# A change to a kernel

A Trainium2 kernel in Tile. Each change is traced through the code before it is run; then its result is given, and at the end why.

## The inputs

From the reference program:

~~~python
D_MODEL = 1024
BATCH = 1
SEQ = 256
DEPTH = 2
GRID_W = 64
CTX_LEN = 256
HEAD_DIM = 64
ROPE_BASE = 10000.0
Q_BLOCK = 128
NORM_EPS = 1e-6
LN_EPS = 1e-5
CONV_CH = D_MODEL // 2
CONV_WIDTH = 31
GQA_HEADS = (D_MODEL // 2) // HEAD_DIM
GQA_KV_HEADS = GQA_HEADS // 4
GQA_GROUP = GQA_HEADS // GQA_KV_HEADS
GQA_Q_W = GQA_HEADS * HEAD_DIM
GQA_KV_W = GQA_KV_HEADS * HEAD_DIM
EVEN_IN = 2 * CONV_CH + GQA_Q_W + 2 * GQA_KV_W
EVEN_MIX = CONV_CH + GQA_Q_W
DIFF_HEADS = D_MODEL // (2 * HEAD_DIM)
DIFF_V_DIM = 2 * HEAD_DIM
DIFF_QK_W = DIFF_HEADS * 2 * HEAD_DIM
ODD_IN = 3 * DIFF_QK_W
FFN_DIM = (7 * D_MODEL) // 2
N_EXPERTS = 8
TOP_K = 2
N_EVEN = (DEPTH + 1) // 2
N_ODD = DEPTH // 2
kernel_name = 'hybrid_conv_gqa_diffattn_moe_dit'
_drawn_inputs = setup_inputs
def setup_inputs(seed: int = 0) -> dict:
    key = jax.random.key(seed)
    ks = iter(jax.random.split(key, 32))
    f32 = jnp.float32
    D, F = D_MODEL, FFN_DIM
    def nrm(shape, scale):
        return jax.random.normal(next(ks), shape, f32) * scale
    def gain(shape):
        return 1.0 + nrm(shape, 0.02)
    return {
        'x': nrm((BATCH, SEQ, D), 1.0),
        'c': nrm((BATCH, D), 1.0),
        'ctx': nrm((BATCH, CTX_LEN, D), 1.0),
        'c_ctx': nrm((D,), 1.0),
        'ada_w': nrm((DEPTH, D, 6 * D), 0.5 * D ** -0.5),
        'ada_b': nrm((DEPTH, 6 * D), 0.02),
        'norm1_g': gain((DEPTH, D)),
        'norm2_g': gain((DEPTH, D)),
        'ev_w_in': nrm((N_EVEN, D, EVEN_IN), D ** -0.5),
        'ev_conv_w': nrm((N_EVEN, CONV_WIDTH, CONV_CH), CONV_WIDTH ** -0.5),
        'ev_ln_g': gain((N_EVEN, CONV_CH)),
        'ev_ln_b': nrm((N_EVEN, CONV_CH), 0.02),
        'ev_q_norm_g': gain((N_EVEN, HEAD_DIM)),
        'ev_k_norm_g': gain((N_EVEN, HEAD_DIM)),
        'ev_w_out': nrm((N_EVEN, EVEN_MIX, D), EVEN_MIX ** -0.5),
        'ev_ffn_wg': nrm((N_EVEN, D, F), D ** -0.5),
        'ev_ffn_wu': nrm((N_EVEN, D, F), D ** -0.5),
        'ev_ffn_wd': nrm((N_EVEN, F, D), F ** -0.5),
        'od_w_in': nrm((N_ODD, D, ODD_IN), D ** -0.5),
        'od_lam': nrm((N_ODD, 4, HEAD_DIM), 0.1),
        'od_subln_g': gain((N_ODD, DIFF_V_DIM)),
        'od_w_out': nrm((N_ODD, DIFF_HEADS * DIFF_V_DIM, D), (DIFF_HEADS * DIFF_V_DIM) ** -0.5),
        'od_router_w': nrm((N_ODD, D, N_EXPERTS), D ** -0.5),
        'od_moe_wg': nrm((N_ODD, N_EXPERTS, D, F), D ** -0.5),
        'od_moe_wu': nrm((N_ODD, N_EXPERTS, D, F), D ** -0.5),
        'od_moe_wd': nrm((N_ODD, N_EXPERTS, F, D), F ** -0.5),
        'final_norm_g': gain((D,)),
    }
def setup_inputs(seed=0):
    import zlib
    import numpy as np
    out = dict(_drawn_inputs(seed))
    spreads = {}
    factors = {'norm1_g': 5.401,
     'norm2_g': 3.923,
     'ev_ln_g': 8.0,
     'ev_ln_b': 8.0,
     'ev_q_norm_g': 8.0,
     'ev_k_norm_g': 8.0,
     'od_lam': 3.533,
     'od_subln_g': 8.0,
     'final_norm_g': 2.783}
    for name, (base, spread) in spreads.items():
        noise = np.random.default_rng([zlib.crc32(name.encode()), seed]).standard_normal(out[name].shape)
        drawn = base * np.exp(spread * noise) if base else spread * noise
        out[name] = __import__('jax').numpy.asarray(drawn.astype(out[name].dtype))
    for name, factor in factors.items():
        out[name] = (out[name] * factor).astype(out[name].dtype)
    return out
~~~

## The kernel

This version passes the check below. Parts that the changes do not touch are left out, as marked.

~~~python
import math
from contextlib import ExitStack
import numpy as np
import concourse.bass as bass
import concourse.tile as tile
from concourse import mybir
from concourse.masks import make_identity
F32 = mybir.dt.float32
F32R = mybir.dt.float32r
I32 = mybir.dt.int32
AF = mybir.ActivationFunctionType
OP = mybir.AluOpType
# ... lines 13 to 17 left out
class Stream:
    def __init__(self, nc, pool, source, order, raw):
# ... lines 20 to 23 left out
        self.tiles, self.left, self.parts = {}, {}, {}
        self.free = [(f"whi{i}", f"wlo{i}") for i in range(4)]
        self.home = set(self.free)
        self.slot = {}
        self.pending = []
        if order is not None:
# ... lines 30 to 32 left out
    def start(self):
        if self.order is not None:
# ... lines 35 to 41 left out
    def more_raw(self, slots):
        self.rawfree += slots
        self.start()
    def load(self, key):
        t = self.rawfree.pop(0)
        src = self.source(key)
        self.nc.sync.dma_start(t.rearrange("p (a b) -> p a b", a=src.shape[1]), src)
        self.tiles[key] = t
        self.left[key] = 2
    def pump(self):
        while self.next_dma < len(self.dmas):
# ... lines 53 to 56 left out
    def used(self, key, n=1):
        self.left[key] -= n
        if self.left[key] == 0:
            self.rawfree.append(self.tiles[key])
        if self.order is not None:
            self.pump()
    def raw(self, key):
        self.log.append(("n", key))
        if self.order is None and key not in self.tiles:
# ... lines 66 to 68 left out
    def split(self, key, half):
# ... lines 70 to 72 left out
        tags = self.free.pop(0)
        hi = self.pool.tile([128, 1024], F32R, name="whi", tag=tags[0], bufs=1)
        lo = self.pool.tile([128, 1024], F32R, name="wlo", tag=tags[1], bufs=1)
        self.nc.scalar.copy(hi, src)
        self.parts[key, half] = (hi, lo)
        self.slot[key, half] = tags
        self.pending.append((key, src, hi, lo))
    def low(self):
        while self.pending:
            key, src, hi, lo = self.pending.pop(0)
            self.nc.vector.tensor_tensor(lo, src, hi.bitcast(F32), op=OP.subtract)
            self.used(key)
    def step(self, n=1):
        if self.order is None:
            return
        self.low()
        while n > 0 and self.free and self.next_split < len(self.splits):
            key, half = self.splits[self.next_split]
            if key not in self.tiles:
                return
            self.split(key, half)
            self.next_split += 1
            n -= 1
    def get(self, key, half):
        self.log.append(("s", key, half))
        if self.order is None:
# ... lines 99 to 102 left out
        else:
            while (key, half) not in self.parts:
# ... lines 105 to 109 left out
        if any(r[2] is self.parts[key, half][0] for r in self.pending):
            self.low()
        return self.parts[key, half]
    def done(self, key, *halves):
        for h in halves:
            self.parts.pop((key, h))
            tags = self.slot.pop((key, h))
            if tags in self.home:
                self.free.append(tags)
def build(nc, tc, a, out, order, dbg=None, stop=None):
    ctx = ExitStack()
    pool = ctx.enter_context(tc.tile_pool(name="sb", bufs=1))
    psum = ctx.enter_context(tc.tile_pool(name="ps", bufs=1, space=bass.MemoryType.PSUM))
    ctx.enter_context(tc.manual_schedule())
    def T(shape, name, dt=F32, tag=None, bufs=1):
        return pool.tile(shape, dt, name=name, tag=tag or name, bufs=bufs)
    PB = {"mm": 4, "tr": 2, "av": 1, "ad": 1}
    def PS(tag, shape=None):
        t = psum.tile([128, 512], F32, name=tag, tag=tag, bufs=PB[tag])
        return t
    def W(name="w", n=512):
        t = pool.tile([128, 640], F32, name=name, tag="w", bufs=3)
        return t[:, :n]
# ... lines 133 to 140 left out
    def parts(hi, lo, src):
        nc.scalar.copy(hi, src)
        nc.vector.tensor_tensor(lo, src, hi.bitcast(F32), op=OP.subtract)
    kview = lambda ap, n: ap.rearrange("(k p) n -> p k n", p=128)
    def source(key):
        kind = key[0]
        if kind == "ada":
# ... lines 148 to 164 left out
        if kind == "odin":
            c0 = key[1] * 1024 + key[2] * 256
            return a["od_w_in"][0][:, c0:c0 + 256].rearrange("(k p) n -> p k n", p=128)
# ... lines 168 to 174 left out
    ws = Stream(nc, pool, source, order, raws)
    cst = T([128, 272], "cst")
    rows = W("rows", 128)[0:24]
    prm = W("prm", 128)
# ... lines 179 to 197 left out
    cwn = T([31, 512], "cwn", tag="cA", )
# ... lines 199 to 224 left out
    zero = W("zero")
# ... lines 226 to 239 left out
    def ada(l, m, native):
        t = T([128, 8, 2], f"mod{l}{m}")
        for cb in range(4):
            key = ("ada", l, m * 4 + cb)
            if cb % 2 == 0:
                ps = PS("ad")
            o = ps[:, (cb % 2) * 256:(cb % 2) * 256 + 256]
            if native:
                r = ws.raw(key).rearrange("p (k n) -> p k n", k=8)
                for k in range(8):
                    mm(o[0:2], s32[:, k, :], r[:, k, :], start=k == 0, stop=k == 7)
                    if k == 3:
                        yield
                ws.used(key, 2)
            else:
                for h in range(2):
                    un = [x.rearrange("p (k n) -> p k n", k=4) for x in ws.get(key, h)]
                    for k in range(4):
                        for q in range(2):
                            mm(o, s4[:, h * 4 + k, :], un[q][:, k, :], start=h == 0 and k == 0 and q == 0,
                               stop=h == 1 and k == 3 and q == 1)
                    ws.done(key, h)
                    ws.step()
                    if h == 0:
                        yield
            if cb % 2 == 0:
                yield
                continue
            nr = 2 if native else 4
            row = W("row")
            nc.scalar.copy(row[0:nr], ps[0:nr])
            yield
            ps = PS("ad")
            for j in range(4):
                tr(ps[:, j * nr:(j + 1) * nr], row[0:nr, j * 128:(j + 1) * 128])
            j0 = (cb // 2) * 4
            b0 = l * 48 + m * 8 + j0
            bias = prmT[:, b0:b0 + 4].unsqueeze(2).to_broadcast([128, 4, 2])
            if native:
                nc.vector.tensor_tensor(t[:, j0:j0 + 4], ps[:, 0:8].rearrange("p (j s) -> p j s", j=4), bias, op=OP.add)
            else:
                nc.vector.tensor_reduce(t[:, j0:j0 + 4], ps[:, 0:16].rearrange("p (j h s) -> p j s h", j=4, h=2),
                                        op=OP.add, axis=AX.X)
                nc.vector.tensor_tensor(t[:, j0:j0 + 4], t[:, j0:j0 + 4], bias, op=OP.add)
            yield
        mod[l, m] = t
    def run(g, n=10 ** 9):
        for _ in range(n):
            try:
                next(g)
            except StopIteration:
                return False
        return True
    def norm_cols(l, which):
        g = prmT[:, 96 + 16 * which + 8 * l:96 + 16 * which + 8 * l + 8].unsqueeze(2).to_broadcast([128, 8, 2])
        A = T([128, 8, 2], f"nA{l}{which}")
        nc.vector.scalar_tensor_tensor(A, mod[l, 1 + 3 * which], 1.0, g, op0=OP.add, op1=OP.mult)
        return A, mod[l, 3 * which]
    def gates(l, m, ns, g):
        for s in range(ns):
            for h in range(2):
                p = PS("tr")
# ... lines 302 to 308 stand in the diff
        nc.vector.tensor_scalar(v, src, scale, eps, op0=OP.mult, op1=OP.add)
        r = SM(n, "r")
        nc.gpsimd.tensor_tensor(r, v, mhalf[:, :n], op=OP.pow)
        return r
    def rms_rows(ts, xn):
        for i, t in enumerate(ts):
            ss = SM(1, "ss")
            nc.scalar.activation(xn[i], X[t], AF.Square, accum_out=ss)
            r = powm(ss, 1, 1.0 / D, 1e-6)
            nc.vector.tensor_scalar(xn[i], X[t], r, None, op0=OP.mult)
            yield
# ... lines 320 to 326 stand in the diff
        for k in range(8):
# ... lines 328 to 334 stand in the diff
                                        op1=OP.add)
            yield k, h
            if hi is not None:
                if prev is not None:
                    parts(hi[:, k - 1, :], lo[:, k - 1, :], prev)
                prev = h
        if hi is not None:
            parts(hi[:, 7, :], lo[:, 7, :], prev)
    def new_h(name):
        return (T([128, 8, 512], name + "hi", F32R, tag="hThi"), T([128, 8, 512], name + "lo", F32R, tag="hTlo"))
    xn = xn_tiles(4)
    run(ada(0, 1, False))
    a00, rr = ada(0, 0, False), rms_rows(range(4), xn)
    for i in range(100):
        more = run(a00, 2)
        if i >= 1:
            run(rr, 1)
        if not more:
            break
    run(rr)
    hT = new_h("hT")
    for _ in norm_T(xn, norm_cols(0, 0), *hT):
        ws.step()
    dump("hT0", hT[0].bitcast(F32))
    if stop == "norm1":
        ctx.close()
        return ws
    ypad = T([128, 4, 2, 286], "ypad", tag="cA")
    for j in range(4):
        nc.gpsimd.memset(ypad[:, j, :, 0:15], 0.0)
        nc.gpsimd.memset(ypad[:, j, :, 271:286], 0.0)
    def ag(col, banks):
        for i in range(4):
# ... lines 368 to 374 left out
            ws.step()
    ba = [PS("mm") for _ in range(4)]
    ag(0, ba)
    for j in range(4):
        nc.scalar.copy(ypad[:, j, :, 15:271], ba[j].rearrange("p (s n) -> p s n", s=2))
    bg = [PS("tr"), PS("tr"), PS("av"), PS("ad")]
    ag(1, bg)
    for j in range(4):
        sg = W("sg")
        nc.scalar.activation(sg, bg[j], AF.Sigmoid)
        y = ypad[:, j, :, 15:271]
        nc.vector.tensor_tensor(y, y, sg.rearrange("p (s n) -> p s n", s=2), op=OP.mult)
    dump("ypad", ypad)
    cacc = T([128, 4, 2, 256], "cacc", tag="cB")
    NP = 20
    cpool = {}
    def conv_v():
        for j in range(4):
            nc.vector.tensor_scalar(cacc[:, j], ypad[:, j, :, 0:256], cw[:, j, 0:1], None, op0=OP.mult)
            yield
            for w in range(1, 31 - NP):
                nc.vector.scalar_tensor_tensor(cacc[:, j], ypad[:, j, :, w:w + 256], cw[:, j, w:w + 1], cacc[:, j],
                                               op0=OP.mult, op1=OP.add)
                yield
            while (j, "done") not in cpool:
                run(convp, 1)
            nc.vector.tensor_tensor(cacc[:, j], cacc[:, j], cpool[j].rearrange("p (s n) -> p s n", s=2), op=OP.add)
            yield
    def conv_p():
# ... lines 404 to 415 left out
        for i, (j, w) in enumerate(todo):
            if i + 1 < len(todo):
                product(i + 1)
            if w > 31 - NP:
                nc.gpsimd.tensor_tensor(cpool[j], cpool[j], prod.pop(i), op=OP.add)
# ... lines 421 to 427 left out
    for i, g in enumerate((gq, gk)):
        for t in range(2):
            nc.gpsimd.tensor_tensor(CG[:, i, t], ropc[:, 0, t], g, op=OP.mult)
# ... lines 431 to 433 left out
            for h in range(2):
                nc.gpsimd.tensor_tensor(ov[:, :, h, :], sv[:, :, h, :], gv[:, :, 1 - h, :], op=OP.mult)
    def rope(o, x, cos, sin, nh, tmp):
        x3 = x.rearrange("p (h d) -> p h d", d=64)
        o3 = o.rearrange("p (h d) -> p h d", d=64)
        t5 = tmp.rearrange("p (h x f i) -> p h x f i", h=nh, x=2, f=2)
        x5 = x.rearrange("p (h x f i) -> p h x f i", h=nh, x=2, f=2)
        s4_ = sin.rearrange("p (x f i) -> p x f i", x=2, f=2)
        for f in range(2):
            sb = s4_[:, :, f, :].unsqueeze(1).to_broadcast([128, nh, 2, 16])
            nc.vector.tensor_tensor(t5[:, :, :, f, :], x5[:, :, :, 1 - f, :], sb, op=OP.mult)
        nc.vector.tensor_tensor(o3, x3, cos.unsqueeze(1).to_broadcast([128, nh, 64]), op=OP.mult)
        nc.vector.tensor_tensor(o, o, tmp, op=OP.add)
# ... lines 447 to 457 left out
    def rope_or_gain(t, i, nh, src, r, dst, tmp):
        n = nh * 64
        xq = W("qn", n)
        nc.vector.tensor_tensor(heads(xq), heads(src), r.unsqueeze(2).to_broadcast([128, nh, 64]), op=OP.mult)
        if t < 2:
            rope(dst, xq, CG[:, i, t], SG[:, i, t], nh, tmp)
        else:
            nc.vector.tensor_tensor(heads(dst), heads(xq), (gq, gk)[i].unsqueeze(1).to_broadcast([128, nh, 64]),
                                    op=OP.mult)
# ... lines 467 to 486 left out
    def q_evac(t):
        sq = W("sq")
# ... lines 489 to 503 left out
    ws.step()
    kv_proj(1)
    krs[0] = kv_evac(0)
    kv_proj(2)
    ws.step()
    krs[1] = kv_evac(1)
    kv_proj(3)
    ws.done(("win", 3, 0), 0, 1)
    bq = [PS("mm") for _ in range(4)]
    un = [[t.rearrange("p (k n) -> p k n", k=2) for t in ws.get(("win", 2, i // 2), i % 2)] for i in range(4)]
    krs[2] = kv_evac(2)
    krs[3] = kv_evac(3)
    for t in range(4):
        for k in range(8):
            mm3(bq[t], [x[:, k, t * 128:(t + 1) * 128] for x in hT], [x[:, k % 2, :] for x in un[k // 2]],
                k == 0, k == 7)
        qrs[t] = q_evac(t) if t < 3 else None
        if t < 2:
            for i in (2 * t, 2 * t + 1):
                kv_T(i, krs.pop(i), PS("av"))
        else:
            q_T(t - 2, qrs.pop(t - 2), PS("tr"))
        run(convp, 3)
    for i in range(4):
        ws.done(("win", 2, i // 2), i % 2)
    def q_last():
        qrs[3] = q_evac(3)
        yield
        q_T(2, qrs.pop(2), PS("tr"))
        yield
        yield
        yield
        q_T(3, qrs.pop(3), PS("tr"))
        yield
# ... lines 538 to 544 stand in the diff
                n -= 1
            else:
                fillers.pop(0)
    def row_max(sc):
        mx = SM(1, "mx")
        nc.vector.tensor_reduce(mx, sc, op=OP.max, axis=AX.X)
        nm = SM(1, "nm")
        nc.vector.tensor_scalar(nm, mx, -0.125, None, op0=OP.mult)
        return nm
    def row_exp(sc, nm):
        pt = pool.tile([128, 512], F32, name="p", tag="p", bufs=4)[:, :sc.shape[1]]
        sm = SM(1, "sum")
        nc.scalar.activation(pt, sc, AF.Exp, bias=nm, scale=0.125, accum_out=sm)
        return pt, sm
    units = [(t, h) for t in range(4) for h in range(8)]
    def ev_A(i):
        t, h = units[i]
        g, rs = h // 4, slice((h % 2) * 64, (h % 2) * 64 + 64)
        nk = 512 if t < 2 else 256
        sc = PS("mm")[:, :nk]
        q = [qT[q][g][rs, (h // 2) % 2, t * 128:(t + 1) * 128] for q in range(2)]
        k = [kT[q][rs, g, 512 - nk:512] for q in range(2)]
        mm3(sc, q, k, True, True)
        st[i] = (sc, row_max(sc))
    def ev_exp(i):
        st[i] = row_exp(*st[i])
    def ev_B(i):
        pt, sm = st[i]
        r = SM(1, "rc")
        nc.vector.reciprocal(r, sm)
        nc.vector.tensor_scalar(pt, pt, r, None, op0=OP.mult)
    def ev_C(i):
        pt, _ = st.pop(i)
# ... lines 578 to 584 left out
        hi, lo = [x[:, 0:nk // 128, s * 128:(s + 1) * 128] for x in st["t", u]]
        src = p[:, :nk].rearrange("p (b n) -> p b n", n=128)
        nc.scalar.copy(hi, src)
        return lambda: nc.vector.tensor_tensor(lo, src, hi.bitcast(F32), op=OP.subtract)
    av = {}
    def ev_D(u):
        t, h = units[2 * u]
        j = h // 2
        hl = st.pop(("t", u))
        nb = 4 if t < 2 else 2
        if j % 2 == 0:
            av[0] = PS("av")
        o = av[0][:, (j % 2) * 256:(j % 2) * 256 + 256]
# ... lines 598 to 601 left out
        if j % 2 == 1:
            for s in range(2):
                rs = slice(s * 64, s * 64 + 64)
                src = av[0].rearrange("p (j s n) -> p s j n", j=2, s=2)[rs, s]
# ... lines 606 to 608 left out
    def conv_ln():
        yn[0] = T([128, 4, 512], "yn", tag="cA")
        for t in range(4):
# ... lines 612 to 619 left out
            nc.vector.tensor_scalar(yn[0][:, t], p, mv[:, 0:1], r, op0=OP.subtract, op1=OP.mult)
            yield
    def conv_silu():
        for j in range(4):
# ... lines 624 to 626 left out
            cs = W("cs")
# ... lines 628 to 631 left out
    n = len(units)
    for i in range(3):
        ev_A(i)
        ev_exp(i)
        run(qlast, 1)
        fill(1)
    ev_B(0)
    ev_B(1)
    for i in range(n + 2):
        if i + 3 < n:
            ev_A(i + 3)
        run(qlast, 1)
        low = ev_C(i) if i < n else None
        if i + 3 < n:
            ev_exp(i + 3)
        if i + 2 < n:
            ev_B(i + 2)
        ws.low()
        run(convg, 2)
        if low:
            low()
        run(convp, 3)
        if i >= 3 and i % 2 == 1:
            ev_D((i - 3) // 2)
        fill(1)
        if i >= 20:
            run(convg)
            run(lng, 1)
        ws.step()
    dump("qT", qT[0][0].bitcast(F32))
    dump("kT", kT[0].bitcast(F32))
# ... lines 663 to 677 stand in the diff
            un = [t.rearrange("p (k n) -> p k n", k=2) for t in ws.get(("wout", 0, half_, kk // 2), kk % 2)]
            for t in range(4):
                for kt in range(2):
                    k = kk * 2 + kt
                    mm3(bo[t], [x[:, k, t * 128:(t + 1) * 128] for x in cat], [x[:, kt, :] for x in un],
                        i == 0 and kt == 0, i == 3 and kt == 1)
            ws.done(("wout", 0, half_, kk // 2), kk % 2)
            ws.step()
# ... lines 686 to 710 stand in the diff
        b = {}
        hi = lo = None
        if c < 14:
            hi = pool.tile([128, 2, 512], F32R, name="hidhi", tag=f"b{c % 2}", bufs=1)
            lo = pool.tile([128, 2, 512], F32R, name="hidlo", tag=f"b{2 + c % 2}", bufs=1)
            hid[c] = (hi, lo)
            sg = {}
            for kind in ("fg", "fu"):
                un = [[t.rearrange("p (k n) -> p k n", k=4) for t in ws.get((kind, c), h)] for h in range(2)]
                for j in range(2):
                    p = PS("mm")
                    for k in range(8):
                        mm3(p, [t[:, k % 4, j * 128:(j + 1) * 128] for t in un[k // 4]],
                            [t[:, k, :] for t in h2], k == 0, k == 7)
                    if j == 1:
                        ws.done((kind, c), 0, 1)
                    if kind == "fg":
                        sg[j] = pool.tile([128, 512], F32, name="silu", tag=("pthi", "ptlo")[j], bufs=2)
                        nc.scalar.activation(sg[j], p, AF.Silu)
                    else:
                        nc.vector.tensor_tensor(sg[j], p, sg[j], op=OP.mult)
# ... lines 732 to 738 stand in the diff
            hl = hid.pop(c - 1)
            un = [ws.get(("fd", c - 1), h) for h in range(2)]
            i = 0
            for t in range(4):
                for o in range(2):
                    p = PS(("tr", "tr", "av")[i % 3])
                    for f in range(2):
                        mm3(p, [x[:, f, t * 128:(t + 1) * 128] for x in hl],
                            [x[:, o * 512:(o + 1) * 512] for x in un[f]], f == 0, f == 1)
                    residual(t, o * 512, o * 512 + 512, p, g, nc.vector if c == 14 else None)
# ... lines 749 to 761 stand in the diff
        dump(f"x2_{t}", X[t])
# ... lines 763 to 770 stand in the diff
    lamb = W("lamb", 256)
    dq(lamb, bass.AP(tensor=a["od_lam"].tensor, offset=a["od_lam"].offset, ap=[[0, 128], [1, 256]]))
    lt = W("lt", 128)
    lr = SM(2, "lr")
    for i in range(2):
        nc.vector.tensor_tensor(lt[:, 64 * i:64 * i + 64], lamb[:, 128 * i:128 * i + 64],
                                lamb[:, 128 * i + 64:128 * i + 128], op=OP.mult)
    nc.vector.tensor_reduce(lr, lt.rearrange("p (i n) -> p i n", i=2), op=OP.add, axis=AX.X)
    le = SM(2, "le")
    nc.scalar.activation(le, lr, AF.Exp)
    nlam = T([128, 1], "nlam")
    nc.vector.tensor_tensor(nlam, le[:, 1:2], le[:, 0:1], op=OP.subtract)
    nc.vector.tensor_scalar(nlam, nlam, -LAM_INIT, None, op0=OP.add)
    gl = bc(a["od_subln_g"], 128, "gl")
    nc.vector.tensor_scalar(gl, gl, 1.0 - LAM_INIT, None, op0=OP.mult)
    qall = T([128, 2, 2, 512], "qall", F32R, tag="cA")
    ocl = T([128, 8, 256], "ocl", F32R, tag="cB")
    och = [T([128, 4, 256], f"och{i}", F32R, tag=f"x{2 + i}") for i in range(2)]
    kv1 = {}
    pend = []
    def late(age):
        while pend and pend[0][0] <= age:
            pend.pop(0)[1]()
    tick = [0]
    def proj1(g):
        q = [qall[:, g % 2, i] for i in range(2)]
        k = [T([128, 2, 512], f"k1{i}", F32R, tag=f"b{(g % 2) * 2 + i}") for i in range(2)]
        v = [T([128, 4, 256], f"v1{i}", F32R, tag=f"b{4 + (g % 2) * 2 + i}") for i in range(2)]
        kv1[g] = (q, k, v)
        def turn(w, r, t0):
            p = PS("tr")
# ... lines 802 to 809 left out
        for w, nt in ((0, 2), (1, 4), (2, 4)):
            un = [[t.rearrange("p (k n) -> p k n", k=4) for t in ws.get(("odin", w, g), h)] for h in range(2)]
            for t in range(nt):
# ... lines 813 to 820 left out
                ws.step()
                tick[0] += 1
                if t % 2 == 1:
# ... lines 824 to 826 left out
                    else:
                        r = W("r")
                        if t0 == 0:
                            tmp = W("rt")
                            for i in range(2):
                                sl = slice(i * 256, i * 256 + 256)
                                rope(r[:, sl], b[:, sl], ropc[:, 0, i], ropc[:, 1, i], 4, tmp[:, sl])
                        else:
                            nc.scalar.copy(r, b)
                        pend.append((tick[0] + (2 if t0 == 0 else 1), lambda w=w, r=r, t0=t0: turn(w, r, t0)))
                yield
                late(tick[0])
    def att1(g):
        q, k, v = kv1.pop(g)
# ... lines 841 to 850 left out
        def B(i):
            p0, m0 = s1.pop(i)
            p1, m1 = s1.pop(i + 1)
# ... lines 854 to 856 left out
            nc.vector.tensor_tensor(r[:, 1:2], r[:, 1:2], nlam, op=OP.mult)
            nc.gpsimd.tensor_scalar(p0, p0, r[:, 0:1], 0.0, op0=OP.mult, op1=OP.add)
            nc.vector.scalar_tensor_tensor(p0, p1, r[:, 1:2], p0, op0=OP.mult, op1=OP.add)
            s1["a", i // 2] = p0
        def C(j):
            at = s1.pop(("a", j))
# ... lines 863 to 865 left out
            hi = pool.tile([128, 512], F32R, name="pthi", tag="pthi", bufs=2)
            lo = pool.tile([128, 512], F32R, name="ptlo", tag="ptlo", bufs=2)
            parts(hi, lo, p)
            s1["t", j] = (hi, lo)
        ob = {}
        def Dd(j):
            h, t, _ = un[2 * j]
            hl = s1.pop(("t", j))
            if j == 0:
                ob[0] = PS("av")
# ... lines 876 to 884 left out
        A(3)
        yield
        for j in range(4):
            C(j)
            if j + 1 < 4:
                B(2 * j + 2)
            if 2 * j + 4 < 8:
                A(2 * j + 4)
                A(2 * j + 5)
            yield
            Dd(j)
            yield
        o4 = ob[0].rearrange("p (j n) -> p j n", j=4)
        sq = W("osq")
        nc.scalar.activation(sq, ob[0], AF.Square)
        ss = SM(4, "oss")
        nc.vector.tensor_reduce(ss, sq.rearrange("p (j n) -> p j n", j=4), op=OP.add, axis=AX.X)
        r = powm(ss, 4, 1.0 / 128, 1e-6)
        on = W("on")
        for j in range(4):
            nc.vector.scalar_tensor_tensor(on[:, j * 128:(j + 1) * 128], ob[0][:, j * 128:(j + 1) * 128], r[:, j:j + 1],
                                           gl, op0=OP.mult, op1=OP.mult)
        yield
        yield
        p = PS("tr")
        for j in range(4):
            h, t, _ = un[2 * j]
            tr(p[:, h * 256 + t * 128:h * 256 + t * 128 + 128], on[:, j * 128:(j + 1) * 128])
        pv = p.rearrange("p (h n) -> p h n", h=2)
        h0 = g * 2
# ... lines 915 to 937 stand in the diff
        for i in range(4):
            un = [t.rearrange("p (k n) -> p k n", k=2) for t in ws.get(("wout", 1, half_, i // 2), i % 2)]
            for t in range(2):
                for kt in range(2):
                    k = i * 2 + kt
                    mm3(bo[t], [och[k // 4][:, k % 4, t * 128:(t + 1) * 128], ocl[:, k, t * 128:(t + 1) * 128]],
# ... lines 944 to 970 stand in the diff
    def best(src, n):
        v = T([128, 2], f"v{n}")
        nc.vector.tensor_reduce(v, src, op=OP.max, axis=AX.X)
        e = T([128, 2, 8], f"eq{n}")
        nc.vector.tensor_tensor(e, src, v.unsqueeze(2).to_broadcast([128, 2, 8]), op=OP.is_equal)
        nc.vector.tensor_tensor(e, e, revb, op=OP.mult)
        m = T([128, 2], f"mr{n}")
        nc.vector.tensor_reduce(m, e, op=OP.max, axis=AX.X)
        nc.vector.tensor_tensor(e, revb, m.unsqueeze(2).to_broadcast([128, 2, 8]), op=OP.is_equal)
        return v, e
    v1, o1 = best(L, 1)
    L2 = T([128, 2, 8], "L2")
    nc.vector.scalar_tensor_tensor(L2, o1, -3.0e38, L, op0=OP.mult, op1=OP.add)
    v2, o2 = best(L2, 2)
    e2 = T([128, 2], "e2")
    nc.vector.tensor_tensor(e2, v2, v1, op=OP.subtract)
    nc.scalar.activation(e2, e2, AF.Exp)
    w1 = T([128, 2], "w1")
    nc.vector.tensor_scalar(w1, e2, 1.0, None, op0=OP.add)
    nc.vector.reciprocal(w1, w1)
    nc.vector.tensor_tensor(e2, e2, w1, op=OP.mult)
    comb = T([128, 2, 8], "comb")
    ctmp = T([128, 2, 8], "ctmp")
    nc.vector.tensor_tensor(comb, o1, w1.unsqueeze(2).to_broadcast([128, 2, 8]), op=OP.mult)
    nc.vector.tensor_tensor(ctmp, o2, e2.unsqueeze(2).to_broadcast([128, 2, 8]), op=OP.mult)
    nc.vector.tensor_tensor(comb, comb, ctmp, op=OP.add)
    mask = T([128, 2, 8], "mask")
    ones = pool.tile([128, 512], F32, name="ones", tag="p", bufs=4)[:, 0:128]
    nc.vector.memset(ones, 1.0)
    nc.vector.tensor_tensor(mask, o1, o2, op=OP.add)
    pp = PS("av")
# ... lines 1002 to 1014 left out
    ya = [T([128, 1024], f"ya{t}", tag=f"x{2 + t}") for t in range(2)]
    hFp = T([128, 2, 2, 512], "hF", F32R, tag="cB")
    def one_hot(poscol, maskcol, tag):
        S = T([128, 2, 128], "S", F32R, tag=tag)
        for t in range(2):
            nc.vector.tensor_scalar(S[:, t], iota, poscol(t), maskcol(t), op0=OP.is_equal, op1=OP.mult)
# ... lines 1021 to 1026 left out
    def rows_of(S, q, hh):
# ... lines 1028 to 1034 left out
        for k in range(4):
            kk = q * 4 + k
            nc.scalar.activation(hh[:, k], p[:, k * 128:(k + 1) * 128], AF.Identity, scale=AB[0][:, kk, 0:1],
                                 bias=AB[1][:, kk, 0:1])
    xg, PTs = {}, {}
    PTb = T([128, 2, 256], "PTb", F32R, tag="b7")
    def gather(e):
# ... lines 1042 to 1045 left out
        hi = T([128, 8, 128], "xghi", F32R, tag=f"b{e % 2}")
        lo = T([128, 8, 128], "xglo", F32R, tag=f"b{2 + e % 2}")
        yield
        for q in range(2):
            hh = W("hg").rearrange("p (k n) -> p k n", k=4)
            rows_of(S, q, hh)
            yield
            parts(hi[:, q * 4:q * 4 + 4], lo[:, q * 4:q * 4 + 4], hh)
        xg[e] = (hi, lo)
# ... lines 1055 to 1057 left out
    def moe_up(i):
        e, c = steps[i]
        b = []
        for kind in ("g", "u"):
            p = PS("mm")
            b.append(p)
            for q in range(4):
# ... lines 1065 to 1069 left out
                ws.step()
            if kind == "g":
                side()
        sg = W("sg2")
        nc.scalar.activation(sg, b[0], AF.Silu)
        nc.vector.tensor_tensor(sg, b[1], sg, op=OP.mult)
# ... lines 1076 to 1082 left out
        parts(hl[0], hl[1], p)
        hF[i] = hl
    def moe_down(i):
        e, c = steps[i]
        if c == 0:
            acc[e] = (PS("av"), PS("ad"))
        hl = hF.pop(i)
        for f in range(4):
            un = ws.get(("d", e, c, f // 2), f % 2)
            for o in range(2):
                mm3(acc[e][o], [x[:, f * 128:(f + 1) * 128] for x in hl], [x[:, o * 512:(o + 1) * 512] for x in un],
                    c == 0 and f == 0, c == 6 and f == 3)
            ws.done(("d", e, c, f // 2), f % 2)
            ws.step()
            if f == 1:
                side()
        if c == 6:
            hi = T([128, 1024], "ohi", F32R, tag="b4")
            lo = T([128, 1024], "olo", F32R, tag="b5")
            for o in range(2):
                parts(hi[:, o * 512:(o + 1) * 512], lo[:, o * 512:(o + 1) * 512], acc[e][o])
            outp[e] = (hi, lo)
    def combine(hl, PT, col, first):
        for t in range(2):
            for o in range(2):
                p = PS("tr")
                for q in range(2):
                    mm(p, PT[:, t * 128:(t + 1) * 128], hl[q][:, o * 512:(o + 1) * 512], start=q == 0, stop=q == 1)
                y = ya[t][:, o * 512:(o + 1) * 512]
                if first:
                    nc.vector.tensor_scalar(y, p, col(t), None, op0=OP.mult)
# ... lines 1114 to 1120 stand in the diff
    def side():
        while jobs and not run(jobs[0], 1):
            jobs.pop(0)
    n = len(steps)
    for i in range(n + 1):
        if i < n:
            e, c = steps[i]
            if c == 1 and e > 0:
                jobs.append(combine(outp.pop(e - 1), PTs.pop(e - 1), lambda t, e=e: comb[:, t, e - 1:e], e == 1))
            if c == 3 and e + 1 < NE:
                jobs.append(gather(e + 1))
            sg = moe_up(i)
        if i >= 1:
            moe_down(i - 1)
        if i < n:
            moe_t(i, sg)
    e = NE - 1
    run(combine(outp.pop(e), PTs.pop(e), lambda t: comb[:, t, e:e + 1], False))
    cnt = nc.values_load(cint[0:1, 0:1], min_val=0, max_val=256)
    ecol = T([128, 1], "ecol")
    nc.vector.memset(ecol, 0.0)
    with tc.If(cnt > 128):
        with tc.For_i(0, NE, 1) as ei:
            oh = T([128, 8], "oh")
            nc.vector.tensor_scalar(oh, iota8, ecol, None, op0=OP.is_equal)
            cols = {}
            for nm, src in (("pos", pos), ("mask", mask), ("comb", comb)):
                x = T([128, 2, 8], "x_" + nm, tag="L2")
                nc.vector.tensor_tensor(x, src, oh.unsqueeze(1).to_broadcast([128, 2, 8]), op=OP.mult)
                y = T([128, 2], "y_" + nm)
                nc.vector.tensor_reduce(y, x, op=OP.add, axis=AX.X)
# ... lines 1152 to 1156 left out
            hh = T([128, 8, 128], "hg2", tag="b6")
            for q in range(2):
                rows_of(S, q, hh[:, q * 4:q * 4 + 4])
            ac = (PS("av"), PS("ad"))
            def wsrc(name, r0, r1, c0, c1):
                w = a[name][0]
                return w[bass.ds(ei, 1), r0:r1, c0:c1].rearrange("o (k p) n -> p (o k) n", p=128)
            rot = [0]
            def rawt(name, r0, r1, c0, c1):
                s = wsrc(name, r0, r1, c0, c1)
# ... lines 1167 to 1171 left out
            for c in range(7):
                b = []
                for nm in ("od_moe_wg", "od_moe_wu"):
                    p = PS("mm")
                    b.append(p)
                    for q in range(2):
                        w = rawt(nm, q * 512, q * 512 + 512, c * 512, c * 512 + 512)
                        for k in range(4):
                            mm(p, hh[:, q * 4 + k], w[:, k, :], start=q == 0 and k == 0, stop=q == 1 and k == 3)
                sg = W("sg3")
                nc.scalar.activation(sg, b[0], AF.Silu)
                nc.vector.tensor_tensor(sg, b[1], sg, op=OP.mult)
                p = PS("tr")
                for f in range(4):
                    tr(p[:, f * 128:(f + 1) * 128], sg[:, f * 128:(f + 1) * 128])
                hf = W("hf3")
                nc.vector.tensor_copy(hf, p)
                for q in range(2):
                    w = rawt("od_moe_wd", c * 512 + q * 256, c * 512 + q * 256 + 256, 0, 1024)
                    for f in range(2):
                        ff = q * 2 + f
                        for o in range(2):
                            mm(ac[o], hf[:, ff * 128:(ff + 1) * 128], w[:, f, o * 512:(o + 1) * 512],
                               start=c == 0 and ff == 0, stop=c == 6 and ff == 3)
            hi = T([128, 1024], "ohi", F32R, tag="b4")
            lo = T([128, 1024], "olo", F32R, tag="b5")
            for o in range(2):
                parts(hi[:, o * 512:(o + 1) * 512], lo[:, o * 512:(o + 1) * 512], ac[o])
            run(combine((hi, lo), PT, lambda t: cols["comb"][:, t:t + 1], False))
            nc.vector.tensor_scalar(ecol, ecol, 1.0, None, op0=OP.add)
    for t in range(2):
# ... lines 1203 to 1212 stand in the diff
        r = powm(ss, 1, 1.0 / D, 1e-6)
        nc.vector.scalar_tensor_tensor(ya[t], X[t], r, fg, op0=OP.mult, op1=OP.mult)
        nc.sync.dma_start(out[0, t * 128:(t + 1) * 128], ya[t])
    ctx.close()
    return ws
_INS = ['x', 'c', 'ctx', 'c_ctx', 'ada_w', 'ada_b', 'norm1_g', 'norm2_g', 'ev_w_in', 'ev_conv_w', 'ev_ln_g',
        'ev_ln_b', 'ev_q_norm_g', 'ev_k_norm_g', 'ev_w_out', 'ev_ffn_wg', 'ev_ffn_wu', 'ev_ffn_wd', 'od_w_in',
        'od_lam', 'od_subln_g', 'od_w_out', 'od_router_w', 'od_moe_wg', 'od_moe_wu', 'od_moe_wd', 'final_norm_g']
def constants():
    cst = np.zeros((128, 272), np.float32)
    i = np.arange(128)
    cst[:, 0:128] = i[:, None] < i[None, :]
    cst[:, 128:256] = i
    cst[:, 256:264] = 8 - np.arange(8)
    cst[:, 264:272] = np.arange(8)
    tok = np.arange(256)
    inv = np.float32(10000.0) ** (-np.arange(16, dtype=np.float32) / np.float32(16))
    ang = np.stack([(tok // 64).astype(np.float32)[:, None] * inv, (tok % 64).astype(np.float32)[:, None] * inv], 1)
    cos, sin = np.cos(ang), np.sin(ang)
    C = np.stack([cos, cos], 2).reshape(256, 64)
    S = np.stack([-sin, sin], 2).reshape(256, 64)
    rope = np.stack([C, S], 0).reshape(2, 2, 128, 64).transpose(2, 0, 1, 3)
    return {"cst": cst, "rope": np.ascontiguousarray(rope, dtype=np.float32)}
def make(arrays, order, dbg=None, stop=None):
    import concourse.bacc as bacc
    nc = bacc.Bacc("TRN2", target_bir_lowering=False, num_devices=1)
    aps = {n: nc.dram_tensor(f"in_{n}_dram", v.shape, mybir.dt.from_np(v.dtype), kind="ExternalInput").ap()
           for n, v in arrays.items()}
    out = nc.dram_tensor("out_0_dram", (1, 256, 1024), F32, kind="ExternalOutput").ap()
    with tile.TileContext(nc) as tc:
        ws = build(nc, tc, aps, out, order, (lambda n, t: dbg(nc, n, t)) if dbg else None, stop)
# ... lines 1244 to 1252 left out
~~~

## The check

Each version is built for the chip and then run in the instruction-level simulator with its race detector on. The run must end, and the outputs must be finite and agree with the reference within bounds. A version can fail by a data race, a semaphore race, a deadlock, NaN or inf, wrong values, a read of memory that it has not written, or a refusal by the build. The simulator fills memory that was never written with NaN and refuses most reads of bytes that still belong to an earlier tile. Tile gives a tile its slot at its first write; tiles of one tag take their slots in the order in which the code first writes them, while other ready work may be reordered; a deadlock over slots is found when the kernel is built.

## Change 1, to the kernel above

~~~diff
--- before.py
+++ after.py
@@ -302,7 +302,7 @@
                 for j in range(4):
                     c = mod[l, m][:, h * 4 + j, s:s + 1]
                     mm(p[:, j * 128:(j + 1) * 128], c.to_broadcast([128, 128]), ident, start=True, stop=True)
-                nc.scalar.copy(g[:, s, h * 512:(h + 1) * 512], p)
+                nc.scalar.copy(g[s][:, h * 512:(h + 1) * 512], p)
                 yield
     def powm(src, n, scale, eps):
         v = SM(n, "v")
@@ -320,7 +320,7 @@
     def xn_tiles(n):
         c = [T([128, 2, 1024], "xnA", tag="cA")] + ([T([128, 2, 1024], "xnB", tag="cB")] if n > 2 else [])
         return [c[i // 2][:, i % 2, :] for i in range(n)]
-    def norm_T(xn, AB, hi, lo):
+    def norm_T(xn, AB, hi, lo, dst=None):
         A, B = AB
         n = len(xn)
         prev = None
@@ -328,7 +328,7 @@
             p = [PS("mm") for _ in range(n // 2)]
             for t in range(n):
                 tr(p[t // 2][:, (t % 2) * 128:(t % 2) * 128 + 128], xn[t][:, k * 128:(k + 1) * 128])
-            h = W("h", n * 128)
+            h = W("h", n * 128) if dst is None else dst[:, k]
             nc.scalar.activation(h[:, 0:256], p[0][:, 0:256], AF.Identity, scale=A[:, k, 0:1], bias=B[:, k, 0:1])
             if n > 2:
                 nc.vector.tensor_scalar(h[:, 256:512], p[1][:, 0:256], A[:, k, 1:2], B[:, k, 1:2], op0=OP.mult,
@@ -538,7 +538,7 @@
     qlast = q_last()
     cat = new_h("cat")
     st = {}
-    fillers = [ada(0, 2, True), ada(0, 4, True), ada(0, 3, True)]
+    fillers = [ada(0, 2, True), ada(0, 4, True), ada(0, 3, True), ada(0, 5, True)]
     def fill(n):
         while n > 0 and fillers:
             if run(fillers[0], 1):
@@ -663,15 +663,16 @@
     dump("cathi", cat[0].bitcast(F32))
     run(convg)
     run(lng)
-    fill(10 ** 6)
     sil = conv_silu()
     def residual(t, c0, c1, ps, g, eng=None):
         tmp = pool.tile([128, 512], F32, name="tmp", tag="p", bufs=4)
-        nc.vector.tensor_tensor(tmp, ps, g[:, t // 2, c0:c1], op=OP.mult)
+        nc.vector.tensor_tensor(tmp, ps, g[t // 2][:, c0:c1], op=OP.mult)
         (eng or nc.gpsimd).tensor_tensor(X[t][:, c0:c1], X[t][:, c0:c1], tmp, op=OP.add)
     X[:] = load_x()
-    g = T([128, 2, 1024], "gate2", tag="cB")
+    g = [T([128, 1024], f"gate2{i}", tag=f"b{i}") for i in range(2)]
     gg = gates(0, 2, 2, g)
+    run(sil, 1)
+    rr = None
     for half_ in range(2):
         bo = [PS("mm") for _ in range(4)]
         for i, kk in enumerate((2, 3, 0, 1)):
@@ -686,25 +687,28 @@
             run(sil, 2)
             if half_ == 0 and i >= 1:
                 run(gg, 2)
+        if half_:
+            run(sil)
+            xn = xn_tiles(4)
+            rr = rms_rows(range(4), xn)
         for t in range(4):
             residual(t, half_ * 512, half_ * 512 + 512, bo[t], g, nc.vector if half_ else None)
+            if half_:
+                run(rr, 1)
     dump("cat", cat[0].bitcast(F32))
     for t in range(4):
         dump(f"x1_{t}", X[t])
     if stop == "mix0":
         ctx.close()
         return ws
-    xn = xn_tiles(4)
-    run(rms_rows(range(4), xn))
-    fillers += [ada(0, 5, True)]
     fill(10 ** 6)
     h2 = new_h("h2")
     for _ in norm_T(xn, norm_cols(0, 1), *h2):
         ws.step()
-    g = T([128, 2, 1024], "gate5", tag="cA")
-    fillers += [ada(1, m, False) for m in (1, 0)]
+    g = [T([128, 1024], f"gate5{i}", tag=f"b{5 + 2 * i}") for i in range(2)]
+    fillers += [ada(1, m, False) for m in (1, 0, 2)]
     gg = gates(0, 5, 2, g)
-    extra = [("b4", "b6"), ("b5", "b7")]
+    extra = [("b4", "b6")]
     ws.more(extra)
     hid = {}
     def ffn_chunk(c):
@@ -732,7 +736,7 @@
                         parts(hi[:, j, :], lo[:, j, :], sg[j])
                     if c == 0:
                         run(gg, 1)
-                    else:
+                    elif j == 0:
                         fill(1)
                     ws.step(1 + j)
         if c >= 1:
@@ -749,13 +753,18 @@
                     i += 1
                     if i in (2, 4):
                         ws.step()
-                    if i == 6:
+                    if i == 6 and c % 2:
                         fill(1)
+                if c == 14:
+                    run(rr, 1)
             ws.done(("fd", c - 1), 0, 1)
             ws.step(2)
     for c in range(15):
         if c == 13:
             ws.fewer(extra)
+        if c == 14:
+            xn = xn_tiles(4)
+            rr = rms_rows(range(4), xn)
         ffn_chunk(c)
     fill(10 ** 6)
     for t in range(4):
@@ -763,8 +772,9 @@
     if stop == "ffn0":
         ctx.close()
         return ws
-    xn = xn_tiles(4)
-    run(rms_rows(range(4), xn))
+    run(rr)
+    fillers += [ada(1, m, True) for m in (4, 3)]
+    fill(4)
     h3 = new_h("h3")
     for _ in norm_T(xn, norm_cols(1, 0), *h3):
         ws.step()
@@ -915,23 +925,29 @@
         parts(och[h0 // 4][:, h0 % 4:h0 % 4 + 2, :], ocl[:, h0:h0 + 2, :], pv)
         yield
     run(proj1(0))
+    atts = []
+    def att_step(n):
+        while n > 0 and atts:
+            if run(atts[0], 1):
+                n -= 1
+            else:
+                atts.pop(0)
     for g in range(4):
-        ag_ = att1(g)
+        atts.append(att1(g))
         if g < 3:
             pg = proj1(g + 1)
-            alive = True
-            while alive:
-                alive = run(pg, 1)
-                run(ag_, 1)
-            run(ag_)
-        else:
-            fillers += [ada(1, m, False) for m in (2, 4, 3)]
-            while run(ag_, 1):
-                fill(2)
+            i = 0
+            while run(pg, 1):
+                att_step(2 if i % 3 == 2 else 1)
+                i += 1
+    ws.more_raw([x for x in (T([128, 2, 2048], "rawx", tag="hTlo")[:, i] for i in range(2))])
+    while atts:
+        att_step(1)
+        fill(1)
     fill(10 ** 6)
     for i in range(2):
         dump(f"och{i}", och[i].bitcast(F32))
-    g = T([128, 2, 1024], "gate2b", tag="cA")
+    g = [T([128, 1024], "gate2b", tag="b0")]
     run(gates(1, 2, 1, g))
     for half_ in range(2):
         bo = [PS("mm") for _ in range(2)]
@@ -944,27 +960,33 @@
                         [x[:, kt, :] for x in un], k == 0, k == 7)
             ws.done(("wout", 1, half_, i // 2), i % 2)
             ws.step()
+        if half_:
+            xn = xn_tiles(2)
+            rr = rms_rows(range(2), xn)
         for t in range(2):
-            residual(t, half_ * 512, half_ * 512 + 512, bo[t], g)
+            residual(t, half_ * 512, half_ * 512 + 512, bo[t], g, nc.vector if half_ else None)
+            if half_:
+                run(rr, 1)
     for t in range(2):
         dump(f"x3_{t}", X[t])
     if stop == "mix1":
         ctx.close()
         return ws
-    xn = xn_tiles(2)
-    run(rms_rows(range(2), xn))
+    run(rr)
+    fillers += [ada(1, 5, True)]
+    fill(2)
+    AB = norm_cols(1, 1)
+    lg = PS("av")
+    ht = T([128, 8, 256], "ht", tag="cB")
+    for k, h in norm_T(xn, AB, None, None, ht):
+        pass
     nhl = T([128, 2, 2, 1024], "nhl", F32R, tag="hThi")
     for t in range(2):
         parts(nhl[:, 0, t], nhl[:, 1, t], xn[t])
-    AB = norm_cols(1, 1)
-    lg = PS("av")
-    hs = {}
-    ht = T([128, 8, 256], "ht", tag="cB")
-    for k, h in norm_T(xn, AB, None, None):
-        nc.vector.tensor_copy(ht[:, k], h)
     for t in range(2):
         for k in range(8):
             mm(lg[:, t * 8:t * 8 + 8], ht[:, k, t * 128:(t + 1) * 128], rw[:, k, :], start=k == 0, stop=k == 7)
+    fill(4)
     L = T([128, 2, 8], "L")
     nc.vector.tensor_copy(L, lg[:, 0:16].rearrange("p (t e) -> p t e", t=2))
     revb = rev.unsqueeze(1).to_broadcast([128, 2, 8])
@@ -1114,7 +1136,7 @@
                 else:
                     nc.vector.scalar_tensor_tensor(y, p, col(t), y, op0=OP.mult, op1=OP.add)
                 yield
-    fillers += [ada(1, 5, False)]
+    ws.step(4)
     fill(10 ** 6)
     run(gather(0))
     jobs = []
@@ -1203,10 +1225,10 @@
         dump(f"ya_{t}", ya[t])
     fg = T([128, 1024], "fg", tag="b7")
     dq(fg, bass.AP(tensor=a["final_norm_g"].tensor, offset=a["final_norm_g"].offset, ap=[[0, 128], [1, 1024]]))
-    g = T([128, 2, 1024], "gate5b", tag="cA")
+    g = [T([128, 1024], "gate5b", tag="b6")]
     run(gates(1, 5, 1, g))
     for t in range(2):
-        nc.vector.tensor_tensor(ya[t], ya[t], g[:, 0], op=OP.mult)
+        nc.vector.tensor_tensor(ya[t], ya[t], g[0], op=OP.mult)
         nc.vector.tensor_tensor(X[t], X[t], ya[t], op=OP.add)
         ss = SM(1, "fss")
         nc.scalar.activation(ya[t], X[t], AF.Square, accum_out=ss)
~~~

### Trace

1. The hunks, in order.
 - `gates` writes `g[s][:, ...]`, so `g` becomes a list of [128,1024] tiles.
 - `norm_T` gains `dst`, which replaces the `W("h")` slot when given.
 - `fillers` of the first attention gains `ada(0, 5, True)`; the later `fill(10 ** 6)` is removed.
 - `gate2` moves from tag cB to b0 and b1; `residual` indexes `g[t // 2]`; one `run(sil, 1)` is added.
 - The second half of the even projection takes `xn` (cA, cB) early and interleaves `rms_rows`.
 - `gate5` moves to b5 and b7; `extra` keeps only ("b4", "b6"); `ada(1, 2)` moves into the FFN fillers, with new fill pacing.
 - Chunk 14 takes `xn` and interleaves `rr`.
 - `ada(1, 4)` and `ada(1, 3)` become native and start with `fill(4)` before h3.
 - The attention loop of layer 1 uses an `atts` list; `more_raw` receives "rawx" views on tag hTlo.
 - `gate2b` goes to b0; the residuals and `rms_rows` are interleaved; `ht` is written directly; `nhl` comes after it.
 - `ada(1, 5)` is native with `fill(2)` and `fill(4)`; `ws.step(4)` replaces the old filler line.
 - `gate5b` goes to b6 and uses `g[0]`.

2. `gates`: is each index of the list present? Calls with `ns` 2 get two-tile lists (`range(2)`); calls with `ns` 1 get one. In layer 1, `residual` runs with t 0 and 1, so `t // 2` is 0. This closes.

3. Is `mod[0, 2]` set once the full fill is gone? A native `ada` yields 2, 3, 2 and 3 times over cb 0..3, which is 10. The attention calls `fill(1)` 3 + 34 = 37 times. `ada(0,2)` ends inside the 11th call, and 0,4 and 0,3 take calls 11 to 30. `ada(0,5)` stands at its 7th yield, after cb 2, with its "ad" bank half filled. No printed line of the projection takes "ad", and `fill(10 ** 6)` follows before `norm_T`. `mod[0, 2]` exists when `gates(0, 2, 2, g)` first runs, and `run(gg, 2)` at i = 1 and 2 makes the four gate writes before the first residual.

4. Does the early `xn` take cA and cB too soon? `yn` sits in cA and is read by `conv_silu`; `run(sil)` stands directly before `xn_tiles(4)`, so those readers come earlier in the code. cacc in cB was read by `conv_ln`, finished by `run(lng)`. Is X[t] complete before its Square? Each `run(rr, 1)` follows `residual(t, ...)` for that t, and Tile tracks the dependency. This closes.

5. FFN: b0 and b1 hold `gate2`, whose last reads are the half-1 residuals; `hidhi` on b0 and b1 comes after. `gate5` on b5 and b7 must not meet the extra split pair: that is now only b4 and b6, and hid uses b0..b3. The `v1` tiles on b5 and b7 come after the last FFN residual. At c = 14, `run(rr, 1)` stands after both o of a given t, so X[t] is final. This closes.

6. `fill(4)` before h3: yields 1 and 2 fall in cb 0, 3 in cb 1 at k == 3, and 4 after `nc.scalar.copy(row[0:nr], ps[0:nr])`. The generator therefore stops with `row` written in tag "w" (3 slots) and read only on resumption. Resumption is at the `fill(1)` after proj1(3). Does something need three more live slots? `norm_T` keeps two h tiles alive, making three with `row`, which fits. In `proj1`, r of w = 0 is queued for tick 4, while at tick 4 w = 1 writes `rt` and another `r`: r, rt, r and row make four. The turn of the old r does not itself depend on the new one, so this is pressure on the slots but not proof of a cycle by itself.

7. `more_raw`, quoted: `[x for x in (T([128, 2, 2048], "rawx", tag="hTlo")[:, i] for i in range(2))]`. Is this two views of one tile? In a generator expression only the iterable `range(2)` is evaluated once; the element `T(...)[:, i]` is evaluated on every trip. Trip i = 0 calls `T` and yields tile A, view [:, 0]. Trip i = 1 calls `T` again and yields tile B, view [:, 1]. `T` calls `pool.tile` with `bufs=1`. A and B are distinct tiles of tag hTlo, each 2 * 2048 * 4 = 16384 bytes per partition, as large as `new_h`'s [128,8,512]. The tag has one slot, so A and B cannot both hold it, although their views would not overlap inside one tile.

8. Following the slots: `self.rawfree += slots` puts A and B in the queue. `load` does `t = self.rawfree.pop(0)` and a DMA into `t`. The first load into A takes hTlo once h3's low part is released; its proj1 readers are earlier in the code, so that part works. The first load into B needs A's release.

9. When is A released? Only after all accesses to A. After the two halves of a key are used, `used` does `self.rawfree.append(self.tiles[key])`, so A returns to the queue and a later `load` writes it again, and so on. The remaining weights are the second out-projection, the native `ada` tiles and eight experts with seven chunks of g, u and d each: far more keys than raw slots. FIFO popping sends keys into A, B and the other raws in turn, so accesses to A continue long after the first load of B.

10. Can reordering break this? B's first load holds key m and waits for A's last accessor, a load or split of some key far beyond m. That later key needs a place among the four home `whi`/`wlo` pairs; those are freed by `ws.done` after matmuls on earlier keys, and tiles of one tag are first written in code order. The split of key m comes before the later key's splits on its tag and reads B. So A's last access waits on key m's split, that waits on B's load, and B's load waits on A's last access. No ready work outside the cycle frees the slot.

11. Could left-out lines of `start` or `pump` avoid loading into both? `load` takes whichever tile heads `rawfree`, and both stay in that list; with so many keys left, both are popped. The loading limit in `pump` is not visible but cannot merge two tiles.

12. The rest, briefly. `ht` in cB: `xn_tiles(2)` uses only cA, so `xn` survives until `parts(nhl...)`. nhl on hThi takes over h3's high part after proj1. `gate2b` on b0 follows k1 of the last group; PTb on b7 and gather's b0 tiles come after it. `gate5b` on b6 comes after hg2. `fill(2)` leaves cb 0 finished with "ad" held, and the later `fill(4)` and `fill(10 ** 6)` resume it before the experts take "ad". No second fault appears in printed lines.

13. Weighing: step 6 is only possible pressure. Steps 7 to 10 give a cycle over the single hTlo slot that follows on every schedule, because A is both reused later and required to be released before B. Build-time slot allocation should find it before any value is computed, so the forecast is a deadlock.

Verdict before the run: it deadlocks (chance of passing: 5 in 100).

### Result

The version deadlocked.

~~~text
DeadlockException: Deadlock detected!
Tile rawx_8605 (needed by I-8926, InstDMACopy from kernel.py::48) is waiting for a slot of tag 'hTlo' of pool 'sb' (bufs=1); all of that tag's slots are held by rawx_8604.
If the tiles on a line above must be live at the same time, raise bufs= for their tag or give some of them another tag.
  line 1271, in kernel: _, order = make(arrays, None)
  line 1264, in make: with tile.TileContext(nc) as tc:
~~~

## Trying a fix

Step 7 found this fault: the generator calls `T` once per trip. The message's rawx_8604 and rawx_8605 are its tiles A and B, both of the single-slot tag hTlo. I-8926 is the `dma_start` in `load` that writes B. One `T` call with two views cures it.

~~~diff
--- before.py
+++ after.py
@@ -941,5 +941,6 @@
                 att_step(2 if i % 3 == 2 else 1)
                 i += 1
-    ws.more_raw([x for x in (T([128, 2, 2048], "rawx", tag="hTlo")[:, i] for i in range(2))])
+    rawx = T([128, 2, 2048], "rawx", tag="hTlo")
+    ws.more_raw([rawx[:, i] for i in range(2)])
     while atts:
         att_step(1)
~~~

Both views now lie in one tile of 16384 bytes per partition, so hTlo needs one slot and no load waits for a sibling tile. That rawx_8604 held the slot implies that h3's low part was released, so the four-slot pressure of step 6 did not block that build. The left-out lines and the second build with prefetching remain the risk: they may hide another wait or a value fault. Chance of passing: 84 in 100.

The patched version passed the check.

The pass confirms that one `T` call with two views cures the fault. The patch keeps two more raw buffers for `load`, gives up no part of the change and adds no order. No other printed line makes views this way. The run does not test the other hunks one by one, and the patched version was not run on a chip. The forecast's second build with prefetching rests on left-out lines; the run shows only that no failure came from there.

## Why change 1 failed

A generator expression evaluates its element once per trip, so a `T` call in it makes a new tile each time, and with `bufs=1` two such tiles of one tag cannot be live together. This follows from the code and the message. The message shows that the first tile still held the slot when the second one's first write needed it, and the deadlock shows that nothing else could release it; that this comes from the recycling in `used` is likely. Before the change no printed line put a tile of tag hTlo into `rawfree`.

On a chip. The build stops while the instructions are being ordered, so no program exists and nothing reaches a chip.

The trace in hindsight. The verdict before the run was right. Step 7 decided it, and steps 8 and 9 carried it to the recycling in `used`.

Step 12 is right that `xn_tiles(2)` uses only cA, since `n > 2` guards xnB. It is false in "`gate2b` on b0 follows k1 of the last group": by `tag=f"b{(g % 2) * 2 + i}"` the k1 tiles of group 3 are on b2 and b3, and b0 last held a k1 tile of group 2. The readers of that tile are also earlier in the code, so nothing else changes.

Step 10 rests on a guess for the edge through split order and the `whi`/`wlo` pairs; the message names only the slot, its holder and the write that waits. Step 11 looks to `start` and `pump`, but the build that failed was `make(arrays, None)`. With `order` None, `used` does not call `pump` and `step` returns at once, so the loads likely come from the left-out branches of `raw` and `get`. The message settles that the build held a load into B, and A can hold the slot only because it was written. The code behind the doubt of step 6 about the "w" tag stands unchanged in the patched version, which passed.

To carry over. When a change hands out views of a tile through a comprehension, check whether the allocating call is evaluated once or on every trip, and compare the number of tiles that must be live together, as recycled ones may have to be, with the `bufs` of the tag.
